# A change to a kernel

A Trainium2 kernel in raw Bass for eight cores. Each change is traced through the code before it is run; then its result is given, and at the end why.

## The inputs

From the reference program:

~~~python
D_MODEL = 1024
BATCH = 8
SEQ = 2048
DEPTH = 1
D_CONF = D_MODEL // 2
D_SC = D_MODEL // 2
GROUP = 128
CONF_KERNEL = 31
SC_KERNEL = 3
N_BRANCH = 2
D_FF = int(math.ceil(8 * D_MODEL / 3 / 256) * 256)
D_IN = 2 * D_CONF + 3 * D_SC + N_BRANCH * D_MODEL
RMS_EPS = 1e-6
LN_EPS = 1e-5
kernel_name = "hybrid_conformer_shortconv_gated_adaln_block"
def setup_inputs(seed: int = 0) -> dict:
    key = jax.random.key(seed)
    ks = jax.random.split(key, 24)
    L, D = DEPTH, D_MODEL
    n = lambda k, shape, s: (jax.random.normal(k, shape, jnp.float32) * s)
    return {
        "x": n(ks[0], (BATCH, SEQ, D), 1.0),
        "c": n(ks[1], (BATCH, D), 1.0),
        "w_ada": n(ks[2], (L, D, 6 * D), 0.3 * D ** -0.5),
        "b_ada": n(ks[3], (L, 6 * D), 0.02),
        "norm1_g": 1.0 + n(ks[4], (L, D), 0.02),
        "w_in": n(ks[5], (L, D, D_IN), D ** -0.5),
        "b_glu": n(ks[6], (L, 2 * D_CONF), 0.02),
        "conf_dw_w": n(ks[7], (L, CONF_KERNEL, D_CONF), CONF_KERNEL ** -0.5),
        "conf_dw_b": n(ks[8], (L, D_CONF), 0.02),
        "conf_ln_g": 1.0 + n(ks[9], (L, D_CONF), 0.02),
        "conf_ln_b": n(ks[10], (L, D_CONF), 0.02),
        "conf_w_out": n(ks[11], (L, D_CONF, D), D_CONF ** -0.5),
        "conf_b_out": n(ks[12], (L, D), 0.02),
        "sc_dw_w": n(ks[13], (L, SC_KERNEL, D_SC), SC_KERNEL ** -0.5),
        "sc_w_out": n(ks[14], (L, D_SC, D), D_SC ** -0.5),
        "b_gate": n(ks[15], (L, N_BRANCH * D), 0.02),
        "w_o": n(ks[16], (L, D, D), D ** -0.5),
        "norm2_g": 1.0 + n(ks[17], (L, D), 0.02),
        "w_gu": n(ks[18], (L, D, 2 * D_FF), D ** -0.5),
        "w_down": n(ks[19], (L, D_FF, D), D_FF ** -0.5),
        "final_g": 1.0 + n(ks[20], (D,), 0.02),
    }
~~~

## The kernel

This version passes the check below. Parts that the changes do not touch are left out, as marked.

~~~python
from contextlib import ExitStack
import numpy as np
import concourse.bass as bass
import concourse.mybir as mybir
from concourse.bass_utils import run_bass_kernel_spmd
F32 = mybir.dt.float32
BF16 = mybir.dt.bfloat16
ALU = mybir.AluOpType
AF = mybir.ActivationFunctionType
NCORES = 8
S = 2048
TU = 512
NR = 4
KD = 8
KF = 22
NV = 260
# ... lines 17 to 21 left out
C_BADA, C_G1, C_BGLU, C_DWB, C_LNG, C_LNB, C_CBO, C_BGATE, C_G2, C_GF, C_DWW, C_SCW, C_EPSR, C_EPSL = (
    0, 48, 56, 64, 68, 72, 76, 84, 100, 108, 116, 244, 256, 257)
NARENA = 53200
O_XS, O_H, O_VEC, O_CST, O_MOD, O_GM, O_BP, M = 0, 65536, 98304, 99344, 100176, 100368, 100432, 100480
SLOT = {"A": M, "B": M + 8192, "C": M + 65536, "D": M + 73728, "CWO": M + 97536, "SWO": M + 49280, "E": M + 41088}
UW, XW, CW = 32 + S, 520, 2 + S
O_U, O_X, O_ST, O_C32, O_CBF, O_CSQ, O_MEAN, O_SQV2, O_RSTD2 = 0, 16640, 33280, 41472, 49664, 53760, 57856, 59904, 61952
O_S, O_V, O_T1, O_SIG = M + 64768, M + 81152, M + 57472, M + 97536
O_WADA, O_RS1, O_JUNK = M + 64768, M + 101632, (M + 105728, M + 49280)
O_XST = (M + 16384, M + 32768, O_X, O_S)
O_CVP, O_GCS, O_ACC = M + 16384, M + 32896, M + 36992
# ... lines 33 to 44 stand in the diff
        self.known, self.noted, self.count = {}, {}, {}
    def again(self):
# ... lines 47 to 51 left out
    def at(self, *key):
        return self.known[key] if self.known else ("mm", 0)
# ... lines 54 to 56 left out
    def wait_ge(self, sem, n):
        if self.had.get(sem, 0) < n:
            self.had[sem] = n
            self.e.wait_ge(self.sems[sem], n)
def _order():
    s = []
    pend = []
    bg = {"dma": 0, "dot": 0}
# ... lines 65 to 85 left out
    def bg_dma():
        if bg["dma"] < NBG:
            s.append(("bg_dma", bg["dma"]))
            bg["dma"] += 1
    def bg_start():
        s.append(("bg_c",))
        for _ in range(NRING):
            bg_dma()
    def bg_step():
        if bg["dot"] < NBG:
            s.append(("bg_dot", bg["dot"]))
            bg["dot"] += 1
# ... lines 98 to 104 stand in the diff
            s.append(("glu", j, r))
    u(2, 0)
# ... lines 107 to 112 left out
    s.extend([("xsh", 0), ("stap",)])
# ... lines 114 to 137 left out
    s.extend([("load", "w4", 0, "CWO"), ("load", "w8", 5, "A")])
    conv(3)
    bg_start()
    for r in range(NR):
# ... lines 142 to 146 left out
    for m in range(KD):
        for r in range(NR):
            s.append(("gate", m, r))
            bg_step()
# ... lines 151 to 157 stand in the diff
        n = place["n"]
        if n < len(loads) - 4:
            s.append(("load",) + loads[n] + ("CDAB"[n % 4],))
# ... lines 161 to 192 stand in the diff
        elif r == 1:
# ... lines 194 to 201 stand in the diff
    def nothing():
        pass
# ... lines 204 to 225 left out
    def group(h, q):
        s.append(("dga", h, q))
        if q < 3:
            s.extend(sums(h, q + 1))
        s.append(("dgb", h, q))
        s.extend([("sqf", 2 * h + 1, 2 * q + 1), ("sqf", 2 * h + 1, 2 * q), ("sqf", 2 * h, 2 * q), ("sqf", 2 * h, 2 * q + 1)])
    def ffn(h, rest):
        todo = []
        for j in range(22):
            if j in (12, 18, 20):
                todo.extend(pairs(h, {12: 0, 18: 1, 20: 2}[j]))
            if j == 19:
                todo.extend(sums(h, 0))
            if j in (10, 12) and h == 1:
                s.append(("back", (j - 10) // 2))
            for r in (2 * h, 2 * h + 1):
                gu(j, r)
                if j == 0 and h == 1:
# ... lines 244 to 249 stand in the diff
                    if todo:
                        s.append(todo.pop(0))
# ... lines 252 to 259 stand in the diff
        next_load()
    ffn(1, [("out", 0, k) for k in range(KD)] + [("out", 1, k) for k in range(KD)])
    for q in range(4):
        group(1, q)
    rest = [("out", f, k) for f in (3, 2) for k in range(KD)]
    for m in range(KD):
        s.extend([("dt", m), ("sqf", 4, m)])
        if m < 2:
            s.append(("stf", 3 - m))
        elif m == 2:
            s.extend([("sm", 0), ("sm", 1)])
# ... lines 271 to 298 left out
SC_W8 = (2, 3, 4)
SEMS = (
# ... lines 301 to 312 stand in the diff
    din = lambda n, s: nc.dram_tensor(n, s, F32, kind="ExternalInput").ap()
    xc_d = din("xc", [NR, 128, KD * TU])
    cb_d = din("cb", [128, 1024])
    wada_d = din("wada", [128, 48 * 1024])
    vecs_d = din("vecs", [128, NV])
# ... lines 318 to 323 left out
    with ExitStack() as st:
        arena = st.enter_context(nc.sbuf_tensor("arena", [128, NARENA], F32))
        ps = st.enter_context(nc.psum_tensor("ps", [128, 8 * TU], F32))
        sems = {n: st.enter_context(nc.semaphore("s_" + n)) for n in SEMS}
        def f32ap(off, n):
            assert off % 4 == 0 and off + 4 * n <= NARENA * 4, (off, n)
            return arena[:, off // 4: off // 4 + n]
# ... lines 331 to 333 left out
        def ring32(off, n, size=TU):
            return [f32ap(off + i * size * 4, size) for i in range(n)]
        xs = f32ap(O_XS, KD * S)
        hbuf = bfap(O_H, KD * S)
        vecs = f32ap(O_VEC, NV)
        cst = bfap(O_CST, 416)
        mod, gm, bp1 = f32ap(O_MOD, 48), f32ap(O_GM, 16), f32ap(O_BP, 8)
        ident32, ones_d, ones_c = cst[:, 0:32], cst[:, 128:256], cst[:, 256:384]
        slot = {k: bfap(v, 4096) for k, v in SLOT.items()}
        slot.update({"H%d" % i: bfap(O_HW + i * 5632, 2816) for i in range(4)})
        upad, xsh, stap = bfap(O_U, 4 * UW), bfap(O_X, 16 * XW), bfap(O_ST, 128 * 32)
        sbuf_s, vbuf, mixed = bfap(O_S, 4 * S), bfap(O_V, 4 * S), bfap(O_MIX, KD * S)
        c32, cbf, csq = f32ap(O_C32, 4 * TU), bfap(O_CBF, 4 * TU), bfap(O_CSQ, 4 * TU)
        mean_sb, sqv2, rstd2 = f32ap(O_MEAN, TU), f32ap(O_SQV2, TU), f32ap(O_RSTD2, TU)
        t1, sig, rs1 = ring32(O_T1, 2), ring32(O_SIG, 2), ring32(O_RS1, 2)
        wada, cact = ring32(O_WADA, NWR, 2048), f32ap(O_CBF, 1024)
# ... lines 350 to 352 left out
        cvp, gcs, acc = [f32ap(O_CVP + i * 8256, CW) for i in range(2)], ring32(O_GCS, 2), ring32(O_ACC, 2)
        gsb, gy = ring32(O_GSB, 2), ring32(O_GY, 2)
# ... lines 355 to 361 stand in the diff
        tsum = [[bfap(o, NP * NH[h]).rearrange("p (j t) -> p j t", t=NH[h]) for o in O_T[h]] for h in range(2)]
        wsum = [[[bfap(o, NP * 128) for o in b] for b in O_S4[h]] for h in range(2)]
        sq4 = [bfap(O_H + i * 512, 256) for i in range(KD)]
        otileb = ring32(O_OT, NOTB, NH[1])
        m1t, u2t, yt = [f32ap(O_M1[h], NH[h]) for h in range(2)], f32ap(O_U2, TU), f32ap(O_Y, TU)
        xhalf = xs[:, KD * 2 * TU:].rearrange("p (k t) -> p k t", t=2 * TU)
        sg, otile = ring32(O_SG, 2), ring32(O_OT, NOT)
        bank = [ps[:, b * TU:(b + 1) * TU] for b in range(8)]
        def vcol(c):
            return vecs[:, c:c + 1]
# ... lines 372 to 390 left out
        at = book.at
        def sig_of(sem, *keys):
            book.note(sem, 1, keys)
            return sems[sem], 1
        def landed(sem, *keys):
            book.note(sem, 16, keys)
            return sems[sem], 16
# ... lines 398 to 400 left out
        def _(e):
# ... lines 402 to 416 left out
            def group(out, pairs, *keys):
                n = len(pairs)
                for i, (lt, rh) in enumerate(pairs):
                    mm = e.matmul(out, lhsT=lt, rhs=rh, start=(i == 0), stop=(i == n - 1))
                mm.then_inc(*done(*keys))
# ... lines 422 to 450 left out
            def u_unit(j, r):
# ... lines 452 to 455 left out
                group(next_bank(("ub", j, r)), w8(s, blk, r), ("ub", j, r))
                group(next_bank(("ua", j, r)), w8(s, blk + 1, r), ("ua", j, r))
            def conv(j, r):
# ... lines 459 to 465 left out
                                      rhs=xsh[:, g * XW + 8 - m: g * XW + 8 - m + TU], start=(m == 0), stop=(m == 7))
# ... lines 467 to 479 stand in the diff
                wait_h(r)
                group(next_bank((kind, j, r)), w8(SC_SLOT[n // 4], n % 4, r), (kind, j, r))
            def gate(m, r):
# ... lines 483 to 486 left out
                group(next_bank(("ga", m, r)), w8(s, blk, r), ("ga", m, r))
# ... lines 488 to 498 left out
                group(out, [(slot["SWO"][:, kt * 1024 + m * 128: kt * 1024 + (m + 1) * 128], tile(vbuf, kt, r))
                            for kt in range(4)], ("gsc", m, r))
            def wo(m, r):
                out = next_bank(("wo", m, r))
                w.wait_ge(*at("w8", 9 + m // 4))
                for kt in range(KD):
                    w.wait_ge(*at("mix", kt, r))
                group(out, [(slot["AB"[m // 4]][:, kt * 512 + (m % 4) * 128: kt * 512 + (m % 4 + 1) * 128], tile(mixed, kt, r))
# ... lines 507 to 515 stand in the diff
                w.wait_ge(*at(*key))
                wait_h(r, "h2")
                group(next_bank(("gg", j, r)), w8(s, blk, r), ("gg", j, r))
                group(next_bank(("gv", j, r)), w8(s, blk + 1, r), ("gv", j, r))
# ... lines 520 to 533 left out
            def pair_a(h, q):
                s1, s2, s3, s4 = wsum[h][q % 2]
# ... lines 536 to 542 stand in the diff
                w.wait_ge(*at("ff", 20, 2 * h))
                w.wait_ge(*at("ff", 20, 2 * h + 1))
# ... lines 545 to 552 left out
            def pair_b(h, q):
                s4 = wsum[h][q % 2][3]
                w.wait_ge(*at("u2", h, q))
# ... lines 556 to 616 left out
        def _(e):
# ... lines 618 to 712 left out
            def bg_silu():
                w.wait_ge(*at("bg_c"))
                e.activation(out=cactG, in_=cactG, func=AF.Silu).then_inc(*sig_of("bg_silu", ("cactG",)))
            def gate(m, r):
                n = m * NR + r
                w.wait_ge(*at("mm_ga", m, r))
                if n > 0:
                    w.wait_ge(*at("gy", (n - 1) // NR, (n - 1) % NR))
# ... lines 721 to 725 left out
                if n > 0:
                    w.wait_ge(*at("mix", (n - 1) // NR, (n - 1) % NR))
                e.activation(out=gsb[1], in_=psum("gb", m, r), func=AF.Sigmoid, bias=vcol(C_BGATE + 8 + m)).then_inc(
                    *sig_of("gate_sig", ("sgb", m, r), ("freed", "gb", m, r)))
            def squares(name, x_key, mm_old, r):
                for k in range(KD):
# ... lines 732 to 734 left out
                    e.activation(out=sq2[k], in_=xk(k, r), func=AF.Square).then_inc(*sig_of("square_a", (name, r, k)))
# ... lines 736 to 743 left out
            def h2(r, k):
                if k % 2 == 0:
                    w.wait_ge(*at("tmp", r, k))
                    w.wait_ge(*at("gm2"))
                    w.wait_ge(*at("mm_gb", 7, r))
                    e.activation(out=hk(k, r), in_=tmpn[0], func=AF.Identity, bias=mod[:, 24 + k:25 + k], scale=gm[:, 8 + k:9 + k]).then_inc(
                        *sig_of("h_act", ("h2", r, k)))
            def gu(j, r):
# ... lines 752 to 758 left out
                    w.wait_ge(*at("xdn", 7, 0))
                e.activation(out=sg[i], in_=psum("gg", j, r), func=AF.Silu).then_inc(
# ... lines 761 to 767 stand in the diff
                w.wait_ge(*at("xdn", k, f))
                if f == 4:
                    dst = sq4[k]
                elif k != CHAIN[f][0]:
# ... lines 772 to 778 left out
                    dst = sqx[i]
                else:
                    dst = total[f % 2]
# ... lines 782 to 784 left out
                e.activation(out=dst[:, 0:n], in_=xf(k, f), func=AF.Square).then_inc(*sig_of("square_a", ("sqf", f, k)))
# ... lines 786 to 800 left out
            def store_last(q):
                for k in (2 * q, 2 * q + 1):
# ... lines 803 to 811 stand in the diff
                    opening()
                elif kind in ("glu", "u"):
# ... lines 814 to 834 left out
                elif kind == "bg_c":
                    bg_silu()
                elif kind == "gate":
                    gate(*a)
                elif kind == "sq2":
                    squares("sq2", ("xwo",), ("mm_st2", a[0] - 1) if a[0] else None, a[0])
                elif kind == "st2":
                    rstd_n("st2", a[0], ("xn", a[0] - 2, 7) if a[0] > 1 else None)
                elif kind == "h2":
# ... lines 844 to 851 stand in the diff
                    pair_copy(*a)
                elif kind == "stf":
# ... lines 854 to 858 left out
        def _(e):
# ... lines 860 to 862 left out
            def sq1_tile(k, r):
# ... lines 864 to 866 left out
                e.tensor_tensor(out=sq1[k], in0=xstk(k, r), in1=xstk(k, r), op=ALU.mult).then_inc(*sig_of("square_d", ("sq1", r, k)))
            def dot_pair(k):
# ... lines 869 to 873 left out
                e.scalar_tensor_tensor(out=junk[1], in0=wada[i][:, 1024:2048], scalar=1.0, in1=cact, op0=ALU.mult, op1=ALU.mult,
                                       accum_out=mod[:, 8 + k:9 + k]).then_inc(*sig_of("dot", ("dot_sc", k)))
                w.wait_ge(*at("wada", k, 0))
                e.scalar_tensor_tensor(out=junk[0], in0=wada[i][:, 0:1024], scalar=1.0, in1=cact, op0=ALU.mult, op1=ALU.mult,
                                       accum_out=mod[:, k:k + 1]).then_inc(*sig_of("dot", ("dot_sh", k)))
            def xhat(k, r):
# ... lines 880 to 882 left out
                e.tensor_tensor(out=xstk(k, r), in0=xstk(k, r), in1=rs1[r % 2], op=ALU.mult).then_inc(*sig_of("xhat", ("xhat", r, k)))
            def h1_tile(k, r):
# ... lines 885 to 887 left out
                e.tensor_scalar(out=hk(k, r), in0=xstk(k, r), scalar1=gm[:, k:k + 1], scalar2=mod[:, k:k + 1],
                                op0=ALU.mult, op1=ALU.add).then_inc(*sig_of("h_dve", ("h1", r, k)))
            def opening():
                e.memset(mod, 0.0).then_inc(*sig_of("setup", ("mod0",)))
                w.wait_ge(*at("vecs"))
                e.tensor_scalar(out=bp1, in0=vecs[:, C_BADA + 8:C_BADA + 16], scalar1=1.0, scalar2=None, op0=ALU.add).then_inc(
# ... lines 894 to 906 left out
            def glu(j, r):
# ... lines 908 to 911 left out
                e.scalar_tensor_tensor(out=upad[:, j * UW + 32 + r * TU: j * UW + 32 + (r + 1) * TU], in0=psum("ua", j, r),
                                       scalar=vcol(C_BGLU + j), in1=sig[i], op0=ALU.add, op1=ALU.mult).then_inc(
                    *sig_of("u_out", ("u", j, r), ("freed", "ua", j, r)))
            def build_stap():
                o3 = stap.rearrange("p (q c) -> p q c", c=32)
                wj = vecs[:, C_DWW:C_DWW + 128]
                i3 = bass.AP(ident32.tensor, ident32.offset, [list(ident32.ap[0]), [0, 128], [1, 32]])
                w3 = bass.AP(wj.tensor, wj.offset, [list(wj.ap[0]), [1, 128], [0, 32]])
# ... lines 920 to 931 stand in the diff
                    w.wait_ge(*at("rstd2", r - 1))
                e.scalar_tensor_tensor(out=sqv2, in0=mean_sb, scalar=-1.0, in1=mean_sb, op0=ALU.mult, op1=ALU.mult).then_inc(
# ... lines 934 to 936 left out
                e.tensor_tensor(out=sqv2, in0=psum("m2", r), in1=sqv2, op=ALU.add).then_inc(
                    *sig_of("ln_dve", ("var", r), ("freed", "m2", r)))
            def ln_s(j, r):
# ... lines 940 to 944 left out
                e.tensor_tensor(out=t1[i], in0=c32[:, j * TU:(j + 1) * TU], in1=mean_sb, op=ALU.subtract).then_inc(
# ... lines 946 to 948 left out
                e.tensor_tensor(out=t1[i], in0=t1[i], in1=rstd2, op=ALU.mult).then_inc(*sig_of("ln_dve", ("t1b", j, r)))
            def sc_v(j, r):
# ... lines 951 to 961 left out
                e.tensor_tensor(out=cv[:, 2 + r * TU: 2 + (r + 1) * TU], in0=psum("sc_v", j, r), in1=gcs[i], op=ALU.mult).then_inc(
                    *sig_of("sc_dve", ("cv_in", j, r), ("freed", "sc_v", j, r)))
            def sc_b(j, r):
# ... lines 965 to 967 left out
                e.scalar_tensor_tensor(out=acc[i], in0=cv[:, r * TU + 1: r * TU + 1 + TU], scalar=vcol(C_SCW + j * 3 + 1), in1=acc[i],
                                       op0=ALU.mult, op1=ALU.add).then_inc(*sig_of("sc_dve", ("acc1", j, r)))
                w.wait_ge(*at("acc1", j, r))
                e.scalar_tensor_tensor(out=acc[i], in0=cv[:, r * TU: r * TU + TU], scalar=vcol(C_SCW + j * 3), in1=acc[i],
                                       op0=ALU.mult, op1=ALU.add).then_inc(*sig_of("sc_dve", ("acc2", j, r)))
                w.wait_ge(*at("acc2", j, r))
                w.wait_ge(*at("mm_sc_b", j, r))
                e.tensor_tensor(out=tile(vbuf, j, r), in0=psum("sc_b", j, r), in1=acc[i], op=ALU.mult).then_inc(
                    *sig_of("sc_dve", ("v", j, r), ("freed", "sc_b", j, r)))
            def bg_dot(c):
                i = c % NRING
                w.wait_ge(*at("bg", c))
# ... lines 980 to 982 left out
                e.scalar_tensor_tensor(out=junkG, in0=ringG[i], scalar=1.0, in1=cactG, op0=ALU.mult, op1=ALU.mult,
# ... lines 984 to 990 stand in the diff
                                       op0=ALU.add, op1=ALU.mult).then_inc(*sig_of("bg_dve", ("gm2",)))
            def gate(m, r):
                n = m * NR + r
                i = r % 2
                w.wait_ge(*at("mm_gco", m, r))
                w.wait_ge(*at("sga", m, r))
                if n > 1:
                    w.wait_ge(*at("mix", (n - 2) // NR, (n - 2) % NR))
                e.scalar_tensor_tensor(out=gy[i], in0=psum("gco", m, r), scalar=vcol(C_CBO + m), in1=gsb[0], op0=ALU.add, op1=ALU.mult).then_inc(
                    *sig_of("gate_dve", ("gy", m, r), ("freed", "gco", m, r)))
                w.wait_ge(*at("mm_gsc", m, r))
                w.wait_ge(*at("sgb", m, r))
                e.tensor_tensor(out=gsb[1], in0=psum("gsc", m, r), in1=gsb[1], op=ALU.mult).then_inc(
# ... lines 1004 to 1007 left out
                e.tensor_tensor(out=tile(mixed, m, r), in0=gsb[1], in1=gy[i], op=ALU.add).then_inc(*sig_of("mix_out", ("mix", m, r)))
            def wo(m, r):
                w.wait_ge(*at("mm_wo", m, r))
                w.wait_ge(*at("xr", r))
                w.wait_ge(*at("mod2"))
                e.scalar_tensor_tensor(out=xk(m, r), in0=psum("wo", m, r), scalar=mod[:, 16 + m:17 + m], in1=xk(m, r),
                                       op0=ALU.mult, op1=ALU.add).then_inc(*sig_of("x_out", ("xwo", m, r), ("freed", "wo", m, r)))
            def h2(r, k):
                w.wait_ge(*at("rsst2", r))
                w.wait_ge(*at("xwo", k, r))
                if k % 2 == 1:
                    w.wait_ge(*at("gm2"))
                    if k > 1 or r > 0:
                        w.wait_ge(*at("h2", r if k > 1 else r - 1, k - 2 if k > 1 else 7))
                    e.scalar_tensor_tensor(out=tmpn[1], in0=xk(k, r), scalar=gm[:, 8 + k:9 + k], in1=rstdn[r % 2],
                                           op0=ALU.mult, op1=ALU.mult).then_inc(*sig_of("norm_dve", ("tmp", r, k), ("xn", r, k)))
                    w.wait_ge(*at("tmp", r, k))
                    w.wait_ge(*at("mm_gb", 7, r))
                    e.tensor_scalar(out=hk(k, r), in0=tmpn[1], scalar1=mod[:, 24 + k:25 + k], scalar2=None, op0=ALU.add).then_inc(
                        *sig_of("h_dve", ("h2", r, k)))
                else:
                    if k > 1 or r > 0:
                        w.wait_ge(*at("h2", r if k > 1 else r - 1, k - 2 if k > 1 else 6))
                    e.tensor_tensor(out=tmpn[0], in0=xk(k, r), in1=rstdn[r % 2], op=ALU.mult).then_inc(
                        *sig_of("norm_dve", ("tmp", r, k), ("xn", r, k)))
            def gu(j, r):
                i = n_gu["i"] % 2
                n_gu["i"] += 1
                w.wait_ge(*at("mm_gv", j, r))
                w.wait_ge(*at("sg", j, r))
# ... lines 1038 to 1059 stand in the diff
                t1, t2, t3 = [t[:, p0:p1, :] for t in tsum[h]]
                for j in range(2 * p0, 2 * p1):
# ... lines 1062 to 1064 left out
                if h == 0:
                    w.wait_ge(*at("spill", 2))
                    w.wait_ge(*at("spill", 3))
                else:
                    w.wait_ge(*at("ot", 1, 7))
                if i == 0:
                    e.tensor_tensor(out=t1, in0=b12, in1=b11, op=ALU.subtract).then_inc(*sig_of("t_out", ("tt", h, c, 0)))
                elif i == 1:
                    e.tensor_tensor(out=t3, in0=b22, in1=b12, op=ALU.subtract).then_inc(*sig_of("t_out", ("tt", h, c, 1)))
                elif i == 2:
                    w.wait_ge(*at("tt", h, c, 0))
                    e.tensor_tensor(out=t2, in0=b22, in1=t1, op=ALU.subtract).then_inc(*sig_of("t_out", ("tt", h, c, 2)))
                else:
                    w.wait_ge(*at("tt", h, c, 2))
                    e.tensor_tensor(out=b12, in0=b21, in1=t2, op=ALU.subtract).then_inc(*sig_of("t_out", ("tt", h, c, 3)))
            def weight_sum(h, q, i):
                s1, s2, s3, s4 = wsum[h][q % 2]
                a11, a12, a21, a22 = [wpart(h, 2 * q + mh, kh) for mh in range(2) for kh in range(2)]
# ... lines 1083 to 1087 left out
                    w.wait_ge(*at("mm_gv", 21, 1))
                elif q == 1:
# ... lines 1090 to 1096 stand in the diff
                    w.wait_ge(*at("mm_dg", 0, 3, 6))
                if i == 0:
                    e.tensor_tensor(out=s1, in0=a21, in1=a22, op=ALU.add).then_inc(*sig_of("s_sum", ("ss", h, q, 0)))
                elif i == 1:
                    w.wait_ge(*at("ss", h, q, 0))
                    e.tensor_tensor(out=s2, in0=s1, in1=a11, op=ALU.subtract).then_inc(*sig_of("s_sum", ("ss", h, q, 1)))
                elif i == 2:
                    w.wait_ge(*at("ss", h, q, 1))
                    e.tensor_tensor(out=s4, in0=a12, in1=s2, op=ALU.subtract).then_inc(*sig_of("s_sum", ("ss", h, q, 2)))
                else:
                    e.tensor_tensor(out=s3, in0=a11, in1=a21, op=ALU.subtract).then_inc(*sig_of("s_sum", ("ss", h, q, 3)))
            def gained_add(src, m, f, *keys):
                x = xf(m, f)
                e.scalar_tensor_tensor(out=x, in0=src, scalar=mod[:, 40 + m:41 + m], in1=x, op0=ALU.mult, op1=ALU.add).then_inc(*sig_of("part", *keys))
            def pair_a(h, q):
                n = NH[h]
                u2, y = u2t[:, 0:n], yt[:, 0:n]
                m, f = 2 * q, 2 * h
                if h == 0:
                    for r in (0, 1):
                        w.wait_ge(*at("xn", r, m + 1))
# ... lines 1118 to 1124 stand in the diff
                    w.wait_ge(*at("xdn", m - 1, f))
                else:
                    w.wait_ge(*at("ff", 21, 2 * h + 1))
                e.tensor_tensor(out=u2, in0=psum("db", h, q)[:, 0:n], in1=m1t[h], op=ALU.add).then_inc(*sig_of("part", ("u2", h, q)))
                w.wait_ge(*at("u2", h, q))
                w.wait_ge(*at("mm_dg", h, q, 2))
                e.tensor_tensor(out=y, in0=psum("dd", h, q)[:, 0:n], in1=u2, op=ALU.add).then_inc(
                    *sig_of("part", ("y", h, q), ("freed", "dd", h, q)))
# ... lines 1133 to 1152 left out
            def add(f, k):
# ... lines 1154 to 1160 left out
                if at_k < KD - 1:
                    e.tensor_tensor(out=total[f % 2][:, 0:n], in0=total[f % 2][:, 0:n], in1=sqx[i][:, 0:n], op=ALU.add).then_inc(
                        *sig_of("added", ("added", f, k)))
                else:
                    w.wait_ge(*(at("mm_stf", f - 2) if f > 1 else at("mm_wo", 7, 3)))
                    e.tensor_tensor(out=totalb[f % 2][:, 0:n], in0=total[f % 2][:, 0:n], in1=sqx[i][:, 0:n], op=ALU.add).then_inc(
                        *sig_of("added", ("added", f, k), ("total", f)))
            def final(f, k):
                n = PIECES[f][1]
                w.wait_ge(*at("rsstf", f))
                if f == 4:
                    w.wait_ge(*at("xg", k))
                    e.tensor_tensor(out=otile3[:, k * 256:(k + 1) * 256], in0=xf(k, 4), in1=rstdn[0][:, 0:256], op=ALU.mult).then_inc(
                        *sig_of("o_tile", ("ot", f, k)))
# ... lines 1175 to 1182 left out
                dst = otile[o] if f < 2 else otileb[o]
                e.scalar_tensor_tensor(out=dst[:, 0:n], in0=xf(k, f), scalar=vcol(C_GF + k), in1=rstdn[f % 2][:, 0:n],
                                       op0=ALU.mult, op1=ALU.mult).then_inc(*sig_of("o_tile", ("ot", f, k)))
            for t in ORDER:
# ... lines 1187 to 1215 left out
                elif kind == "gate":
# ... lines 1217 to 1232 stand in the diff
                    weight_sum(*a)
                elif kind == "dga":
# ... lines 1235 to 1239 left out
                elif kind == "sqf" and a[0] < 4 and a[1] != CHAIN[a[0]][0]:
                    add(*a)
# ... lines 1242 to 1244 left out
        def _(e):
# ... lines 1246 to 1249 left out
            def load(kind, i, s):
# ... lines 1251 to 1253 left out
                e.dma_start(out=slot[s][:, 0:n], in_=w_d[kind][i]).then_inc(*landed("d_" + s, (kind, i)))
            def gains(k):
                w.wait_ge(*at("dot_sc", k))
                w.wait_ge(*at("bp1"))
                e.tensor_scalar(out=gm[:, k:k + 1], in0=mod[:, 8 + k:9 + k], scalar1=bp1[:, k:k + 1], scalar2=vecs[:, C_G1 + k:C_G1 + k + 1],
                                op0=ALU.add, op1=ALU.mult).then_inc(*sig_of("modul", ("gm1", k)))
                w.wait_ge(*at("dot_sh", k))
                e.tensor_tensor(out=mod[:, k:k + 1], in0=mod[:, k:k + 1], in1=vecs[:, C_BADA + k:C_BADA + k + 1], op=ALU.add).then_inc(
                    *sig_of("modul", ("sh1", k)))
            def opening():
                e.dma_start(out=cst, in_=cst_d).then_inc(*landed("d_cst", ("cst",)))
# ... lines 1265 to 1269 left out
                w.wait_ge(*at("vecs"))
# ... lines 1271 to 1280 left out
            def h1_tile(k, r):
                w.wait_ge(*at("xhat", r, k))
                e.tensor_scalar(out=hk(k, r), in0=xstk(k, r), scalar1=gm[:, k:k + 1], scalar2=mod[:, k:k + 1],
                                op0=ALU.mult, op1=ALU.add).then_inc(*sig_of("h_pool", ("h1", r, k)))
# ... lines 1285 to 1317 left out
        def _(e):
# ... lines 1319 to 1324 left out
            def load_wada(k):
                i = k % NWR
                for h in (1, 0):
                    if k >= NWR:
                        w.wait_ge(*at("dot_sh" if h == 0 else "dot_sc", k - NWR))
                    e.dma_start(out=wada[i][:, h * 1024:(h + 1) * 1024], in_=wada_d[:, (k + 8 * h) * 1024:(k + 8 * h + 1) * 1024]).then_inc(
                        *landed("d_wada%d%d" % (i, h), ("wada", k, h)))
            def opening():
                e.dma_start(out=cact, in_=cb_d).then_inc(*landed("d_cb", ("cb",)))
                e.dma_start(out=vecs, in_=vecs_d).then_inc(*landed("d_vec", ("vecs",)))
# ... lines 1335 to 1349 left out
            def shifted(r):
# ... lines 1351 to 1359 left out
                for i in range(4):
                    for p in range(4):
                        c0 = 24 + r * TU - 8 * p
                        dst = xsh[32 * p:32 * p + 32, :].rearrange("p (j c) -> p j c", j=4)[:, :, i * XW:(i + 1) * XW]
                        src = upad[32 * i:32 * i + 32, :].rearrange("p (j c) -> p j c", j=4)[:, :, c0:c0 + XW]
                        e.dma_start(out=dst, in_=src).then_inc(*landed("d_xsh", ("xsh", r)))
            def bg_c():
                for r in range(NR):
                    w.wait_ge(*at("xsh", r))
                e.dma_start(out=cactG, in_=cb_d).then_inc(*landed("d_bgc", ("bg_c",)))
            def bg_dma(c):
                w.wait_ge(*at("mm_cv", 3, 3))
                if c >= NRING:
                    w.wait_ge(*at("bg_dot", c - NRING))
                e.dma_start(out=ringG[c % NRING], in_=wada_d[:, (16 + c) * 1024:(17 + c) * 1024]).then_inc(
                    *landed("d_bg%d" % (c % NRING), ("bg", c)))
# ... lines 1376 to 1389 stand in the diff
                w.wait_ge(*at("mm_dg", 0, 3, 6))
# ... lines 1391 to 1407 stand in the diff
                n_ot["i"] = n_ot["i"] + 1 if (f, k) != (1, 7) else 0
                w.wait_ge(*at("ot", f, k))
                src = otile[o] if f < 2 else otileb[o]
                e.dma_start(out=outT3[:, k, c0:c0 + n], in_=src[:, 0:n]).then_inc(*landed("d_ot%d" % o, ("stored", f, k)))
            def store_last(q):
                for k in (2 * q, 2 * q + 1):
                    w.wait_ge(*at("ot", 4, k))
                e.dma_start(out=outT3[:, 2 * q:2 * q + 2, 3 * TU + 256:4 * TU],
                            in_=otile3[:, q * 512:(q + 1) * 512].rearrange("p (k t) -> p k t", k=2)).then_inc(*landed("d_last%d" % q, ("last", q)))
            for t in ORDER:
# ... lines 1418 to 1424 left out
                elif kind == "bg_dma":
# ... lines 1426 to 1435 stand in the diff
                    back(*a)
# ... lines 1437 to 1460 left out
def _prep(x, c, w_ada, b_ada, norm1_g, w_in, b_glu, conf_dw_w, conf_dw_b, conf_ln_g, conf_ln_b, conf_w_out,
# ... lines 1462 to 1466 left out
    vecs = np.zeros((128, NV), np.float32)
# ... lines 1468 to 1529 left out
~~~

## The check

Each version is built for the chip and then run in the instruction-level simulator with its race detector on. The run must end, and the outputs must be finite and agree with the reference within bounds. A version can fail by a data race, a semaphore race, a deadlock, NaN or inf, wrong values, a read of memory that it has not written, or a refusal by the build. The simulator fills memory that was never written with NaN and refuses most reads of bytes that still belong to an earlier tile.

## Change 1, to the kernel above

~~~diff
--- before.py
+++ after.py
@@ -33,12 +33,12 @@
 O_MIX, O_GSB, O_GY = M + 16384, M + 57472, M + 105728
 O_AB, O_SG, O_OT, O_OT3 = M + 16384, M + 81920, M + 102400, 0
 O_N2, O_N2SQ, O_SUMB = M + 94208, M + 86016, M + 61440
-O_HW, O_CF = O_H + 10240, M + 102400
+O_HW = O_H + 10240
 O_T = ((32768, 44032, 55296), (0, 8448, 16896))
 O_S4 = (((O_OT, O_OT + 2816, O_OT + 5632, O_N2 + 4096), (O_H + 1024, O_H + 3840, O_H + 6656, O_H + 9472)),
         ((O_H, O_H + 2816, O_H + 5632, O_N2 + 4096), (O_OT, O_OT + 2816, O_OT + 5632, 25344)))
 O_M1, O_U2, O_Y = (O_H + 12288, O_H + 8448), O_SG, O_SG + 2048
-NBG, NRING = 24, 7
+NBG, NRING = 32, 6
 NWR, NOT, NOTB = 4, 4, 6
 class Book:
     def __init__(self):
@@ -98,7 +98,9 @@
             bg_dma()
             if bg["dot"] == NBG:
                 s.append(("bg_end",))
-                s.extend([("xr", r) for r in range(NR)])
+                s.extend([("xr", r) for r in range(2)])
+            elif bg["dot"] in (14, 22):
+                s.append(("xr", 2 + bg["dot"] // 20))
     s.append(("open",))
     for r in range(2):
         for j in range(2):
@@ -151,7 +153,6 @@
         if m in (1, 3, 5):
             s.append(("load", "w8", 7 + m // 2, "AB"[(m // 2) % 2]))
     s.extend([("load", "w8", 10, "B"), ("load", "w8", 11, "C"), ("load", "w8", 12, "D")])
-    gt = {"init": False, "tick": 0, "dot": 0, "dma": 0, "fin": False}
     loads = [(k + sfx, i) for sfx in ("", "b") for (k, n0, n1) in (("w8", 11, 22), ("wd", 0, 8)) for i in range(n0, n1)]
     place = {"n": 2}
     def next_load():
@@ -161,32 +162,10 @@
         if n == len(loads) - 5:
             s.extend([("load",) + loads[n + 1 + i] + ("H%d" % i,) for i in range(4)])
         place["n"] += 1
-    def gt_dma():
-        if gt["dma"] < 16:
-            s.append(("gt_dma", gt["dma"]))
-            gt["dma"] += 1
-    def gt_step():
-        if not gt["init"]:
-            gt["init"] = True
-            s.append(("gt_c",))
-            gt_dma()
-            gt_dma()
-            return
-        gt["tick"] += 1
-        if gt["tick"] < 3 or gt["tick"] % 2 == 0:
-            return
-        if gt["dot"] < 16:
-            s.append(("gt_dot", gt["dot"]))
-            gt["dot"] += 1
-            gt_dma()
-        elif not gt["fin"]:
-            gt["fin"] = True
-            s.append(("gt_end",))
     def gu(j, r):
         s.append(("gu", j, r))
         if j % 2 == 1 and r % 2 == 1:
             next_load()
-        gt_step()
     def wo(r, after):
         if r == 0:
             o = [(m, 0) for m in range(4)] + [(m, 1) for m in range(4)] + [(m, 0) for m in range(4, KD)]
@@ -194,8 +173,10 @@
             o = [(m, 1) for m in range(4, KD)]
         else:
             o = [(m, r) for m in range(KD)]
-        for (m, rr) in o:
+        for (i, (m, rr)) in enumerate(o):
             s.append(("wo", m, rr))
+            if r > 0 and i < 4:
+                s.append(("pr2", i, r - 1))
             if rr == 3 and m in (3, 7):
                 next_load()
             after()
@@ -244,6 +225,8 @@
                     s.append(("stf", r - 2))
                 elif rest:
                     s.append(rest.pop(0))
+                    if h == 0 and j < 3 and s[-1][2] in (1, 2, 3, 4) and s[-1][1] == 2:
+                        s.append(("pr2", s[-1][2] - 1, 3))
                     if s[-1][0] == "h2" and s[-1][2] == 7:
                         s.append(("spill", s[-1][1]))
                 for _ in range(1 if j < 20 else 2):
@@ -252,8 +235,6 @@
         assert not rest
         s.extend(todo + pairs(h, 3))
     ffn(0, [("h2", 2, k) for k in range(KD)] + [("st2", 3)] + [("h2", 3, k) for k in range(KD)])
-    while not gt["fin"]:
-        gt_step()
     for q in range(4):
         group(0, q)
         next_load()
@@ -301,12 +282,12 @@
     "mm", "d_cb", "d_vec", "d_cst", "d_x00", "d_x01", "d_x10", "d_x11", "d_x20", "d_x21", "d_x30", "d_x31",
     "d_w00", "d_w01", "d_w10", "d_w11", "d_A", "d_B", "d_C", "d_D", "d_E", "d_CWO", "d_SWO", "d_H0", "d_H1", "d_H2", "d_H3", "d_xsh",
     "d_wada00", "d_wada01", "d_wada10", "d_wada11", "d_wada20", "d_wada21", "d_wada30", "d_wada31",
-    "d_bgc", "d_bg0", "d_bg1", "d_bg2", "d_bg3", "d_bg4", "d_bg5", "d_bg6", "d_gtc", "d_gt0", "d_gt1", "d_xr0", "d_xr1", "d_xr2", "d_xr3",
+    "d_bgc", "d_bg0", "d_bg1", "d_bg2", "d_bg3", "d_bg4", "d_bg5", "d_xr0", "d_xr1", "d_xr2", "d_xr3",
     "d_ot0", "d_ot1", "d_ot2", "d_ot3", "d_ot4", "d_ot5", "d_last0", "d_last1", "d_last2", "d_last3", "added", "gained", "o_pool",
     "zeroed", "csilu", "setup", "square_a", "square_d", "rstd", "xhat", "dot", "modul", "h_act", "h_dve", "h_pool",
     "sigm", "u_out", "stap", "conv_act", "conv_bf", "ln_act", "ln_dve", "s_out", "gcopy", "sc_dve", "sc_act",
-    "d_sp", "d_back0", "d_back1", "t_out", "s_sum", "first_a", "part",
-    "gate_sig", "gate_dve", "mix_out", "bg_silu", "bg_dve", "x_out", "norm_dve", "silu_g", "ff_out", "gt_silu", "gt_dve", "o_tile",
+    "d_sp2", "d_sp3", "d_back0", "d_back1", "t_out", "s_sum", "first_a", "part",
+    "gate_sig", "gate_dve", "mix_out", "bg_silu", "bg_dve", "x_out", "norm_dve", "silu_g", "ff_out", "o_tile",
 )
 def emit(book):
     nc = bass.Bass("TRN2", target_bir_lowering=False)
@@ -355,7 +336,6 @@
         cactG, junkG, ringG = f32ap(0, 1024), f32ap(4096, 1024), ring32(8192, NRING, 1024)
         sq2 = [bfap(O_N2SQ + i * 1024, TU) for i in range(8)]
         rstdn, tmpn = ring32(O_N2, 2), ring32(O_N2 + 4096, 2)
-        cactF, ringF, modh2 = f32ap(O_CF, 1024), ring32(O_CF + 4096, 2), f32ap(O_CF + 8192, 16)
         abuf = bfap(O_AB, 22 * 2 * TU)
         sqx, total, totalb = ring32(O_N2SQ, 2), ring32(O_N2SQ + 4096, 2), [bfap(O_SUMB + i * 1024, TU) for i in range(2)]
         otile3 = f32ap(O_OT3, 8 * 256)
@@ -467,13 +447,13 @@
                 mm.then_inc(*done(("cv", j, r)))
             def ln_a(r):
                 out = take(6, ("mu", r))
-                for j in range(4):
-                    w.wait_ge(*at("cbf", j, r))
-                group(out, [(ones_c, cbf[:, j * TU:(j + 1) * TU]) for j in range(4)], ("mu", r))
+                for i in range(2):
+                    w.wait_ge(*at("cbf", i, r))
+                group(out, [(ones_c, cbf[:, i * TU:(i + 1) * TU]) for i in range(2)], ("mu", r))
                 out = take(7, ("m2", r))
-                for j in range(4):
-                    w.wait_ge(*at("csq", j, r))
-                group(out, [(ones_c, csq[:, j * TU:(j + 1) * TU]) for j in range(4)], ("m2", r))
+                for i in range(2):
+                    w.wait_ge(*at("csq2", i, r))
+                group(out, [(ones_c, csq[:, 2 * i * TU:(2 * i + 1) * TU]) for i in range(2)], ("m2", r))
             def sc_part(kind, q, j, r):
                 n = j * 3 + q
                 w.wait_ge(*at("w8", SC_W8[n // 4]))
@@ -507,9 +487,9 @@
                             for kt in range(KD)], ("wo", m, r))
             def stat(name, src, r):
                 out = take(6, (name, r))
-                for k in range(KD):
-                    w.wait_ge(*at(src, r, k))
-                group(out, [(ones_d, sq2[k]) for k in range(KD)], (name, r))
+                for i in range(4):
+                    w.wait_ge(*at("pr2", i, r))
+                group(out, [(ones_d, sq2[2 * i]) for i in range(4)], (name, r))
             def gu(j, r):
                 key = ("w8" if r < 2 else "w8b", 11 + j // 2)
                 s, blk = SLOT_OF[key], (j % 2) * 2
@@ -536,7 +516,7 @@
                 t1, t2, t3 = tsum[h]
                 w.wait_ge(*at(("wd", "wdb")[h], 2 * q))
                 w.wait_ge(*at(("wd", "wdb")[h], 2 * q + 1))
-                w.wait_ge(*at("gt2"))
+                w.wait_ge(*at("mod2"))
                 for j in range(20):
                     for nh in range(2):
                         w.wait_ge(*at("ff", j, 2 * h + nh))
@@ -761,7 +741,7 @@
                     *sig_of("silu_g", ("sg", j, r), ("freed", "gg", j, r)))
             def pair_copy(h, q):
                 w.wait_ge(*at("mm_dg", h, q, 0))
-                w.wait_ge(*(at("u2", h, q - 1) if q else at("gt2")))
+                w.wait_ge(*(at("u2", h, q - 1) if q else at("mod2")))
                 e.activation(out=m1t[h], in_=psum("da", h, q)[:, 0:NH[h]], func=AF.Identity).then_inc(*sig_of("first_a", ("m1", h, q)))
             def square_f(f, k):
                 n = PIECES[f][1]
@@ -803,9 +783,6 @@
                     w.wait_ge(*at("ot", 4, k))
                 e.dma_start(out=outT3[:, 2 * q:2 * q + 2, 3 * TU + 256:4 * TU],
                             in_=otile3[:, q * 512:(q + 1) * 512].rearrange("p (k t) -> p k t", k=2)).then_inc(*landed("d_last%d" % q, ("last", q)))
-            def gt_c():
-                w.wait_ge(*at("gt_c"))
-                e.activation(out=cactF, in_=cactF, func=AF.Silu).then_inc(*sig_of("gt_silu", ("cactF",)))
             for t in ORDER:
                 kind, a = t[0], t[1:]
                 if kind == "open":
@@ -844,8 +821,6 @@
                     h2(*a)
                 elif kind == "gu":
                     gu(*a)
-                elif kind == "gt_c":
-                    gt_c()
                 elif kind == "sqf":
                     square_f(*a)
                 elif kind == "dga":
@@ -920,12 +895,22 @@
                 w.wait_ge(*at("cst"))
                 e.tensor_tensor(out=o3, in0=i3, in1=w3, op=ALU.mult).then_inc(*sig_of("stap", ("stap",)))
             def conv(j, r):
+                if j % 2 == 0:
+                    return
+                i = j // 2
                 w.wait_ge(*at("c32", j, r))
                 if r > 0:
                     w.wait_ge(*at("mm_mu", r - 1))
                 else:
                     w.wait_ge(*at("dot_sh", KD - 1))
-                e.tensor_copy(out=cbf[:, j * TU:(j + 1) * TU], in_=c32[:, j * TU:(j + 1) * TU]).then_inc(*sig_of("conv_bf", ("cbf", j, r)))
+                e.tensor_tensor(out=cbf[:, i * TU:(i + 1) * TU], in0=c32[:, (j - 1) * TU:j * TU], in1=c32[:, j * TU:(j + 1) * TU],
+                                op=ALU.add).then_inc(*sig_of("conv_bf", ("cbf", i, r)))
+                w.wait_ge(*at("csq", j, r))
+                lo = csq[:, (j - 1) * TU:j * TU]
+                e.tensor_tensor(out=lo, in0=lo, in1=csq[:, j * TU:(j + 1) * TU], op=ALU.add).then_inc(*sig_of("conv_bf", ("csq2", i, r)))
+            def pair_sq2(i, r):
+                w.wait_ge(*at("sq2", r, 2 * i + 1))
+                e.tensor_tensor(out=sq2[2 * i], in0=sq2[2 * i], in1=sq2[2 * i + 1], op=ALU.add).then_inc(*sig_of("square_d", ("pr2", i, r)))
             def ln_a(r):
                 w.wait_ge(*at("mean", r))
                 if r > 0:
@@ -984,7 +969,7 @@
                                        accum_out=mod[:, 16 + c:17 + c]).then_inc(*sig_of("bg_dve", ("bg_dot", c)))
             def bg_end():
                 w.wait_ge(*at("bg_dot", NBG - 1))
-                e.tensor_tensor(out=mod[:, 16:40], in0=mod[:, 16:40], in1=vecs[:, C_BADA + 16:C_BADA + 40], op=ALU.add).then_inc(
+                e.tensor_tensor(out=mod[:, 16:48], in0=mod[:, 16:48], in1=vecs[:, C_BADA + 16:C_BADA + 48], op=ALU.add).then_inc(
                     *sig_of("bg_dve", ("mod2",)))
                 w.wait_ge(*at("mod2"))
                 e.scalar_tensor_tensor(out=gm[:, 8:16], in0=mod[:, 32:40], scalar=1.0, in1=vecs[:, C_G2:C_G2 + 8],
@@ -1038,22 +1023,6 @@
                 w.wait_ge(*(at("mm_dg", 0, 3, 6) if r > 1 else at("mm_wo", 7, 3)))
                 e.tensor_tensor(out=ff(j, r), in0=psum("gv", j, r), in1=sg[i], op=ALU.mult).then_inc(
                     *sig_of("ff_out", ("ff", j, r), ("freed", "gv", j, r)))
-            def gt_zero():
-                e.memset(modh2, 0.0).then_inc(*sig_of("gt_dve", ("modh0",)))
-            def gt_dot(c):
-                h, i = c % 2, c % 2
-                w.wait_ge(*at("gt", c))
-                w.wait_ge(*at("cactF"))
-                w.wait_ge(*(at("gt_dot", c - 1) if c else at("modh0")))
-                e.scalar_tensor_tensor(out=bank[7], in0=ringF[i], scalar=1.0, in1=cactF[:, h * 512:(h + 1) * 512], op0=ALU.mult, op1=ALU.mult,
-                                       accum_out=modh2[:, c:c + 1]).then_inc(*sig_of("gt_dve", ("gt_dot", c)))
-            def gt_end():
-                mh = modh2.rearrange("p (n h) -> p n h", h=2)
-                w.wait_ge(*at("gt_dot", 15))
-                e.tensor_tensor(out=mod[:, 40:48], in0=mh[:, :, 0], in1=mh[:, :, 1], op=ALU.add).then_inc(*sig_of("gt_dve", ("gt_e",)))
-                w.wait_ge(*at("gt_e"))
-                e.tensor_tensor(out=mod[:, 40:48], in0=mod[:, 40:48], in1=vecs[:, C_BADA + 40:C_BADA + 48], op=ALU.add).then_inc(
-                    *sig_of("gt_dve", ("gt2",)))
             def pair_sum(h, c, i):
                 p0, p1 = TCUT[c]
                 b11, b12, b21, b22 = [fpair(h, kh, nh, p0, p1) for kh in range(2) for nh in range(2)]
@@ -1090,7 +1059,7 @@
                     for k in range(4, KD):
                         w.wait_ge(*at("stored", 1, k))
                 elif h == 0:
-                    w.wait_ge(*at("gt2"))
+                    w.wait_ge(*at("mod2"))
                     w.wait_ge(*at("h2", 3, 6))
                     w.wait_ge(*at("h2", 3, 7))
                 else:
@@ -1118,7 +1087,7 @@
                 else:
                     w.wait_ge(*at("back", 0))
                     w.wait_ge(*at("back", 1))
-                w.wait_ge(*at("gt2"))
+                w.wait_ge(*at("mod2"))
                 w.wait_ge(*at("m1", h, q))
                 w.wait_ge(*at("mm_dg", h, q, 1))
                 if q:
@@ -1217,16 +1186,12 @@
                     gate(*a)
                 elif kind == "wo":
                     wo(*a)
+                elif kind == "pr2":
+                    pair_sq2(*a)
                 elif kind == "h2":
                     h2(*a)
                 elif kind == "gu":
                     gu(*a)
-                elif kind == "gt_c":
-                    gt_zero()
-                elif kind == "gt_dot":
-                    gt_dot(*a)
-                elif kind == "gt_end":
-                    gt_end()
                 elif kind == "tt":
                     pair_sum(*a)
                 elif kind == "ss":
@@ -1376,14 +1341,15 @@
             def x_again(r):
                 w.wait_ge(*at("t1b", 3, 3))
                 w.wait_ge(*at("mm_m2", 3))
-                w.wait_ge(*at("mod2"))
+                if r < 2:
+                    w.wait_ge(*at("mod2"))
                 dst = xs[:, r * 4096:(r + 1) * 4096] if r < 2 else xhalf[:, :, (r - 2) * TU:(r - 1) * TU]
                 src = xc_d[r] if r < 2 else xc_d[r].rearrange("p (k t) -> p k t", k=KD)
                 e.dma_start(out=dst, in_=src).then_inc(*landed("d_xr%d" % r, ("xr", r)))
             def spill(r):
                 w.wait_ge(*at("xn", r, 7))
                 dst = xsp_d.rearrange("p (k t) -> p k t", k=KD)[:, :, (r - 2) * TU:(r - 1) * TU]
-                e.dma_start(out=dst, in_=xhalf[:, :, (r - 2) * TU:(r - 1) * TU]).then_inc(*landed("d_sp", ("spill", r)))
+                e.dma_start(out=dst, in_=xhalf[:, :, (r - 2) * TU:(r - 1) * TU]).then_inc(*landed("d_sp%d" % r, ("spill", r)))
             def back(i):
                 w.wait_ge(*at("spill", 2))
                 w.wait_ge(*at("spill", 3))
@@ -1391,17 +1357,6 @@
                 n = 4 * 2 * TU
                 e.dma_start(out=xs[:, KD * 2 * TU + i * n:KD * 2 * TU + (i + 1) * n], in_=xsp_d[:, i * n:(i + 1) * n]).then_inc(
                     *landed("d_back%d" % i, ("back", i)))
-            def gt_c():
-                w.wait_ge(*at("gm2"))
-                w.wait_ge(*at("mix", 7, 3))
-                w.wait_ge(*at("mm_gco", 7, 3))
-                e.dma_start(out=cactF, in_=cb_d).then_inc(*landed("d_gtc", ("gt_c",)))
-            def gt_dma(c):
-                n, h, i = 40 + c // 2, c % 2, c % 2
-                if c >= 2:
-                    w.wait_ge(*at("gt_dot", c - 2))
-                e.dma_start(out=ringF[i], in_=wada_d[:, n * 1024 + h * 512: n * 1024 + (h + 1) * 512]).then_inc(
-                    *landed("d_gt%d" % i, ("gt", c)))
             def store(f, k):
                 c0, n = PIECES[f]
                 o = n_ot["i"] % (NOT if f < 2 else NOTB)
@@ -1426,10 +1381,6 @@
                     bg_dma(*a)
                 elif kind == "xr":
                     x_again(*a)
-                elif kind == "gt_c":
-                    gt_c()
-                elif kind == "gt_dma":
-                    gt_dma(*a)
                 elif kind == "spill":
                     spill(*a)
                 elif kind == "back":
~~~

### Trace

1. The diff, in order.
 - `O_CF` goes. `NBG, NRING` become 32 and 6.
 - `bg_step` emits `xr` 2 and 3 at dots 14 and 22, and `xr` 0 and 1 at the end.
 - The `gt` program goes: schedule, `cactF`, `ringF`, `modh2`, DVE reads and writes of bank 7, semaphores.
 - `pr2` events enter `wo` and `ffn`.
 - `d_sp` splits into `d_sp2` and `d_sp3`.
 - `ln_a` uses two paired `cbf` tiles and two paired `csq` tiles; `stat` uses four paired `sq2` tiles.
 - `gt2` waits become `mod2`; `bg_end` covers columns 16 to 47.
 - `x_again` drops `mod2` for r of 2 and 3.

2. Ring bytes. `ringG` starts at 8192 with 4096-byte slots, so six slots end at 8192 + 24576 = 32768. `xhalf` starts at float KD\*2\*TU = 8192, byte 32768. The old seventh slot covered 32768 to 36864. Does an early `xr` 2 overwrite the ring, `cactG` or `junkG`? They all lie below 32768, so no byte is shared.

3. Ring traffic. c runs 0 to 31 and the DMA source is `(16 + c) * 1024`, ending at 48\*1024, the width of `wada_d`. `accum_out` reaches column 47 of the 48 in `mod`. The first six loads go free. c=6 takes slot 0 and waits `bg_dot` 0; c=31 takes slot 1 and waits `bg_dot` 25. Semaphores `d_bg0` to `d_bg5` match `c % NRING`. The gate loop alone calls `bg_step` 8\*4 = 32 times, so dot 32 and `bg_end` are emitted by the last gate at the latest, before any `wo`. The bias slice `C_BADA+16:C_BADA+48` stays inside the 48 columns before `C_G1`.

4. Early `xr` 2 and 3 write bytes 32768 to 65536. Former tenants include the tail of `xsh` (to 33280), `stap`, `c32`, `cbf`, `csq`, `mean_sb`, `sqv2` and `rstd2`. `x_again` still waits `t1b` (3,3) and `mm_m2` 3. The conv matmuls come before `mm_m2` 3 on the PE, and the Trainium skill's TensorE page says matmuls complete in program order. `t1b` (3,3) follows `t1a` in the same `t1`, and so follows the reads of `mean_sb` and `c32`; it reads `rstd2` itself. The removed `mod2` guarded ring bytes that no longer reach here. For r of 0 and 1 the wait remains, and those bytes are the ring.

5. Can `xr` 2 hang the queue it shares with `bg_dma`? When it is emitted, 6 + 14 = 20 chunks have been issued. Only a DVE order with dot 20 ahead of `t1b` (3,3) could close a loop. The few lines between `bg_start` and the gates are left out, but the printed gate loop provides most of the dots and follows the norm work. No loop appears.

6. Paired LN. On DVE, `conv` returns for even j. For j=1, i=0: it waits `c32` (1,r) and adds c32 tiles 0 and 1 into cbf tile 0. For j=3, i=1: tiles 2 and 3 into cbf tile 1. It then waits `csq` (j,r) and adds into csq tile j-1, that is 0 or 2. PE reads cbf tiles 0 and 1, and csq `2*i*TU`, tiles 0 and 2, after `("cbf", i, r)` and `("csq2", i, r)`: names and tiles agree. The even tile's ACT write comes earlier on the same counted engine stream; the ACT lines themselves are left out.

7. Could the next r overwrite a csq tile while DVE reads it? `mm_m2` (r) is signalled only after both `csq2` are awaited, so a writer gated by `mm_m2` is gated by the DVE reads too. cbf itself waits `mm_mu` (r-1), or the final `dot_sh` for r=0, where `cact` sat at `O_CBF`. The sums are four-operand totals regrouped, with one extra bf16 rounding; the mean is unchanged in scale. No factor is lost.

8. Paired sq2. `pair_sq2` waits `sq2` (r,2i+1). All eight squares come from ACT on one increasing semaphore `square_a`, so tile 2i is covered as well. `stat` waits four `pr2` keys and reads tiles 0, 2, 4, 6. `squares` of the next r waits `mm_st2` of the previous one, which needs all four `pr2`, so neither the odd nor the even tile is overwritten early.

9. Are all `pr2` events emitted, and early enough? `wo(1)` has items m=4..7, i=0..3, giving `pr2` (0..3, 0). `wo(2)` and `wo(3)` give r of 1 and 2. For r=3, `ffn(0)` pops one item per `gu`: `h2` 2,0 and 2,1 at j=0, 2,2 and 2,3 at j=1, 2,4 at j=2. So k=1..4 yields `pr2` 0..3. `("st2", 3)` has no index 2, but it is the ninth pop, at j=4, where `j < 3` short-circuits. It also follows every `pr2` of r=3. A `st2` r-1 placed before `wo(r)` would deadlock; those lines are left out, but `rest` holding `h2` 2 and then `st2` 3 fits `st2` r-1 after `wo(r)`.

10. Removed `gt2` waits. `weight_sum` for h=0, q=0 writes M+102400 to M+110848, over old `CWO` (to M+105728) and `gy` (M+105728 to M+109824). The old `gt_c` waited `mix` (7,3) and `mm_gco` (7,3). Is that ordering lost? The new branch waits `h2` (3,6) and (3,7). Those need `xwo` and hence `mm_wo` (7,3), which PE issues after `gco` and after waiting `mix`. `tmpn` at M+98304 is covered by the same two keys. The order survives.

11. Other replaced waits. DVE `pair_a` reads `mod[:, 40+m]`; `mod2` follows the add over 16:48, so the writer is covered. Bank 7 lost its DVE writer, so the PE wait has nothing left to guard there. `m1t[0]` is written after `mm_dg`, which follows the `gu` matmuls reading that h area. The prior bank bookkeeping is left out and unaltered.

12. Spills. `spill` 2 and 3 now increment separate semaphores to 16 each, and `back` and `pair_sum` wait both. The DMA page of the Trainium skill warns that two flights sharing a semaphore can satisfy a wait early; the split removes that possibility.

13. Weighing. No fault was followed to a failure. The riskiest new access is the early `xr` 2 into `xhalf` beside a live ring; the ring ending at exactly 32768, together with the waits on `t1b` (3,3) and `mm_m2` 3, closes it. The remaining doubt lies in the left-out placement of `st2`. The forecast is a pass.

Verdict before the run: it passes the check (chance of passing: 85 in 100).

### Result

The version passed the check.

## Why change 1 passed

A near version failed with a semaphore race:

~~~text
SemaphoreRace: DVE (I-7474) waits for semaphore $183 s_d_sp >= 16, which can be met by SP (I-8531) (incremented it to 16) and also by SP (I-8533) (incremented it to 32): on hardware the wait may pass after either.
~~~

From that version to this one:

~~~diff
--- before.py
+++ after.py
@@ -287,5 +287,5 @@
     "zeroed", "csilu", "setup", "square_a", "square_d", "rstd", "xhat", "dot", "modul", "h_act", "h_dve", "h_pool",
     "sigm", "u_out", "stap", "conv_act", "conv_bf", "ln_act", "ln_dve", "s_out", "gcopy", "sc_dve", "sc_act",
-    "d_sp", "d_back0", "d_back1", "t_out", "s_sum", "first_a", "part",
+    "d_sp2", "d_sp3", "d_back0", "d_back1", "t_out", "s_sum", "first_a", "part",
     "gate_sig", "gate_dve", "mix_out", "bg_silu", "bg_dve", "x_out", "norm_dve", "silu_g", "ff_out", "o_tile",
 )
@@ -1350,5 +1350,5 @@
                 w.wait_ge(*at("xn", r, 7))
                 dst = xsp_d.rearrange("p (k t) -> p k t", k=KD)[:, :, (r - 2) * TU:(r - 1) * TU]
-                e.dma_start(out=dst, in_=xhalf[:, :, (r - 2) * TU:(r - 1) * TU]).then_inc(*landed("d_sp", ("spill", r)))
+                e.dma_start(out=dst, in_=xhalf[:, :, (r - 2) * TU:(r - 1) * TU]).then_inc(*landed("d_sp%d" % r, ("spill", r)))
             def back(i):
                 w.wait_ge(*at("spill", 2))
~~~

The easiest place to break is the pair of spills. `spill(2)` and `spill(3)` are separate DMAs from SP, and `pair_sum` on the Vector engine waits for both when `h == 0`, because the `tsum[0]` buffers lie over `xhalf`, which the spills read.

With one `d_sp`, those waits are for 16 and 32. The near version's message names this: DVE waits `s_d_sp >= 16`, which SP can meet by the increment to 16 or by the one to 32. The Trainium skill's DMA page states the rule: two DMAs in flight on one semaphore can fill each other's count. `landed("d_sp%d" % r, ("spill", r))` gives each spill its own count, so a wait for 16 has one source.

The kernel before the change also shared `d_sp` and passed. Likely (not run) the deleted gate loads protected it: `gt_dma` followed `spill(2)` on SP, `gt_dot` waited for that load, and DVE later produced `xn` (3, 7), which `spill(3)` awaits. The DMA page says an SDMA engine's semaphore write lands after that SDMA engine's earlier writes. The spill and the load each span 128 partitions and so use all 16 SDMA engines, so the load's arrival implied the first spill's. With `gt_dma` gone, no printed line orders the first spill's landing before the second's issue.

On a chip. No chip run of this version is shown, and a pass in the simulator leaves that open.

The trace in hindsight. The forecast was right. Step 12 decided it: it names the split and the DMA page's warning, though briefly, and step 13 ranked the early `xr` 2 as riskiest instead. Neither says why the earlier shared `d_sp` passed.

Step 7 is false in part: "with one extra bf16 rounding" holds for `csq` only. For `cbf`, two `c32` tiles in fp32 are added and the sum rounded once, where each tile was rounded before, so no rounding is added. Step 1 is false in a detail: it lists "DVE reads and writes of bank 7" among what went, but the deleted `gt_dot` only wrote `bank[7]`, as a throwaway output, and read `ringF` and `cactF` in SBUF.

Steps 5, 6, 7, 9 and 11 leaned on left-out lines: what sits between `bg_start` and the gates, the ACT writers of `csq`, the place of `st2`, and the bank bookkeeping. The result settles those doubts for the simulator.

To carry over. When a change deletes work that lay between two DMAs sharing a semaphore, check whether a wait in that work was what ordered the first DMA's landing before the second's issue; if so, and nothing else orders the second DMA's increments after the first's or after the lower-count wait, the lower-count wait may be met by either DMA's increments, and giving each DMA its own semaphore, as here, is one cure.
